# A change to a kernel

A Trainium2 kernel in Tile for eight cores. Each change is traced through the code before it is run; then its result is given, and at the end why.

## The inputs

From the reference program:

~~~python
D_MODEL = 1024
BATCH = 1
SEQ = 1024
DEPTH = 1
POOL_WIDTH = D_MODEL // 2
POOL_WINDOWS = (2, 4, 8, 16)
N_POOL_GROUPS = len(POOL_WINDOWS)
POOL_GROUP = POOL_WIDTH // N_POOL_GROUPS
SSD_HEAD_DIM = 64
SSD_INNER = D_MODEL
SSD_HEADS = SSD_INNER // SSD_HEAD_DIM
SSD_GROUPS = 2
SSD_HPG = SSD_HEADS // SSD_GROUPS
SSD_STATE = 128
CONV_WIDTH = 4
CHUNK = 128
CONV_CH = SSD_INNER + 2 * SSD_GROUPS * SSD_STATE
MIX_WIDTH = POOL_WIDTH + SSD_INNER
OFF_POOL = 0
OFF_Z = OFF_POOL + POOL_WIDTH
OFF_XBC = OFF_Z + SSD_INNER
OFF_DT = OFF_XBC + CONV_CH
IN_WIDTH = OFF_DT + SSD_HEADS
D_FF = 4 * D_MODEL
N_MOD = 6
EPS = 1e-5
kernel_name = "hybrid_pool_ssd_adaln_block"
_drawn_inputs = setup_float32
def setup_float32(seed: int = 0) -> dict:
    key = jax.random.key(0)
    ks = jax.random.split(key, 20)
    f32 = jnp.float32
    L = DEPTH
    x = jax.random.normal(ks[0], (BATCH, SEQ, D_MODEL), f32)
    c = jax.random.normal(ks[1], (BATCH, D_MODEL), f32)
    w_ada = jax.random.normal(ks[2], (L, D_MODEL, N_MOD * D_MODEL), f32) * D_MODEL ** -0.5
    b_ada = jax.random.normal(ks[3], (L, N_MOD * D_MODEL), f32) * 0.02
    g_mix = 1.0 + 0.02 * jax.random.normal(ks[4], (L, D_MODEL), f32)
    w_in = jax.random.normal(ks[5], (L, D_MODEL, IN_WIDTH), f32) * D_MODEL ** -0.5
    conv_w = jax.random.normal(ks[6], (L, CONV_WIDTH, CONV_CH), f32) * CONV_WIDTH ** -0.5
    conv_b = jax.random.normal(ks[7], (L, CONV_CH), f32) * 0.02
    dt0 = jnp.exp(jax.random.uniform(ks[8], (L, SSD_HEADS), f32, np.log(1e-3), np.log(1e-1)))
    dt_bias = dt0 + jnp.log(-jnp.expm1(-dt0))
    a_log = jnp.log(jax.random.uniform(ks[9], (L, SSD_HEADS), f32, 1.0, 16.0))
    d_skip = 1.0 + 0.1 * jax.random.normal(ks[10], (L, SSD_HEADS), f32)
    g_ssd = 1.0 + 0.02 * jax.random.normal(ks[11], (L, SSD_INNER), f32)
    w_pool = jax.random.normal(ks[12], (L, N_POOL_GROUPS, POOL_GROUP, POOL_GROUP), f32) * POOL_GROUP ** -0.5
    pool_scale = 1.0 + 0.1 * jax.random.normal(ks[13], (L, POOL_WIDTH), f32)
    w_out = jax.random.normal(ks[14], (L, MIX_WIDTH, D_MODEL), f32) * MIX_WIDTH ** -0.5
    g_mlp = 1.0 + 0.02 * jax.random.normal(ks[15], (L, D_MODEL), f32)
    w_up = jax.random.normal(ks[16], (L, D_MODEL, D_FF), f32) * D_MODEL ** -0.5
    w_down = jax.random.normal(ks[17], (L, D_FF, D_MODEL), f32) * D_FF ** -0.5
    g_final = 1.0 + 0.02 * jax.random.normal(ks[18], (D_MODEL,), f32)
    return {"x": x, "c": c, "w_ada": w_ada, "b_ada": b_ada, "g_mix": g_mix, "w_in": w_in,
            "conv_w": conv_w, "conv_b": conv_b, "dt_bias": dt_bias, "a_log": a_log,
            "d_skip": d_skip, "g_ssd": g_ssd, "w_pool": w_pool, "pool_scale": pool_scale,
            "w_out": w_out, "g_mlp": g_mlp, "w_up": w_up, "w_down": w_down, "g_final": g_final}
def setup_float32(seed=0):
    import zlib
    import numpy as np
    out = dict(_drawn_inputs(seed))
    spreads = {}
    factors = {'g_mix': 4.339,
     'conv_b': 6.597,
     'd_skip': 200.0,
     'g_ssd': 18.032,
     'g_mlp': 11.399,
     'g_final': 23.919,
     'pool_scale': 2.974}
    for name, (base, spread) in spreads.items():
        noise = np.random.default_rng([zlib.crc32(name.encode()), seed]).standard_normal(out[name].shape)
        drawn = base * np.exp(spread * noise) if base else spread * noise
        out[name] = __import__('jax').numpy.asarray(drawn.astype(out[name].dtype))
    for name, factor in factors.items():
        out[name] = (out[name] * factor).astype(out[name].dtype)
    return out
def setup_inputs():
    return {k: jnp.asarray(v).astype(jnp.bfloat16) for k, v in setup_float32(0).items()}
~~~

## The kernel

This version passes the check below. Parts that the changes do not touch are left out, as marked.

~~~python
import numpy as np
import ml_dtypes
import concourse.bass as bass
import concourse.tile as tile
from concourse import mybir
from concourse.libnrt import (
    PhysicalAddress,
    get_dma_mask_from_physical,
    logical_to_physical_core_id,
)
F32 = mybir.dt.float32
BF = mybir.dt.bfloat16
ALU = mybir.AluOpType
ACTF = mybir.ActivationFunctionType
EPS = 1e-5
GROUPS = [list(range(8))]
OFF_Z, OFF_XBC, OFF_DT = 512, 1536, 3072
HAL = 16
SYNC = mybir.DependencyInfo(mybir.DependencyClass.Sync, mybir.DependencyReason.DATA)
NEG = -1.0e30
def input_shard_spec():
    return {
        "w_ada": (None, ("core_a", "core_b", "hbm"), None),
        "c": (None, ("core_a", "core_b", "hbm")),
        "w_up": (None, None, ("core_b", "hbm")),
        "w_down": (None, ("core_b", "hbm"), None),
    }
def _tables():
    tab = np.zeros((8, 128, 80), np.float32)
    for c in range(8):
        tab[c, :, 0] = 0.0 if c == 0 else 1.0
        for g, w in enumerate((2, 4, 8, 16)):
            for l in range(16):
                tab[c, :, 1 + g * 16 + l] = w / min(l + 1, w) if c == 0 else 1.0
        for j in range(8):
            for i in range(8):
                tab[c, i, 65 + j] = 1.0 if j < i < c else 0.0
            tab[c, 8, 65 + j] = 0.0 if j < c else NEG
    return tab
def _phys(arm, rank):
    node = arm.logical - arm.logical % 8
    return logical_to_physical_core_id(node + rank, arm.node_id_4, trn_type="TRN2")
def kernel(tc, ins, outs):
    nc = tc.nc
    V, S, T, G, P = nc.vector, nc.scalar, nc.tensor, nc.gpsimd, nc.sync
# ... lines 46 to 58 left out
    with ExitStack() as es:
        pool = es.enter_context(tc.sbuf_pool(name="sb", bufs=1))
        psp = es.enter_context(tc.psum_pool(name="ps", bufs=8))
        def sb(shape, dt, name, tag=None):
            return pool.tile(shape, dt, name=name, tag=tag or name)
        def ps(shape, dt, name):
            return psp.tile(shape, dt, name=name, tag="ps")
        modr1 = sb([128, 8, 16], F32, "modr1")
        modr2 = sb([128, 8, 32], F32, "modr2")
        atr = sb([8, 2], F32, "atr")
        st_rx = sb([128, 8, 128], BF, "st_rx")
# ... lines 70 to 72 left out
        ROWS = ((0, 72), (72, 128))
        prt_in = [
            [sb([128, 8, b - a], BF, f"prt_in{w}{i}") for i in range(3)] for w, (a, b) in enumerate(ROWS)
        ]
        fin = [nc.dram_tensor(f"fin{w}", [8, b - a, 1024], BF) for w, (a, b) in enumerate(ROWS)]
        shared = [modr1, modr2, atr, st_rx, st_pr] + u2par + [rr_all] + prt_in[0] + prt_in[1] + fin
        cc = es.enter_context(
            tc.collective(replica_groups=GROUPS, shared_outs=[t[:] for t in shared], sems=31)
        )
        s_m1, s_m2, s_at, s_st = cc.sems[0:4]
        s_pr = cc.sems[13]
        s_rr, s_rrl = cc.sems[14:16]
# ... lines 85 to 91 left out
        def hold(load, dep):
            tc.add_manual_dep(load.ins, dep.ins.name, SYNC, reason="keep the DMA engines free")
# ... lines 94 to 112 left out
        S.dma_start(out=ident[:], in_=ident_d[:])
        ba = sb([48, 128], BF, "ba")
        S.dma_start(out=ba[:], in_=ins["b_ada"][0].rearrange("(a b) -> a b", a=48))
        wi_b = sb([128, 8, 256], BF, "wi_b")
        P.dma_start(out=wi_b[:, 0:3, :], in_=w_in[:, 0:3, OFF_XBC + 1024 : OFF_XBC + 1280])
        tab = sb([128, 80], F32, "tab")
        P.dma_start(out=tab[:], in_=tab_d[bass.ds(pid, 1), :, :].rearrange("o p c -> (o p) c"))
        wi_d = sb([128, 8, 16], BF, "wi_d")
        P.dma_start(out=wi_d[:], in_=w_in[:, :, OFF_DT:3088])
        wi_x = sb([128, 8, 1024], BF, "wi_x")
        ones = sb([128, 128], BF, "ones")
        G.memset(ones[:], 1.0)
        ones32 = sb([128, 128], F32, "ones32")
        G.memset(ones32[:], 1.0)
        A3 = sb([96, 128], BF, "A3")
        G.memset(A3[:], 0.0)
        pv_tx = sb([128, 8, 128], BF, "pv_tx")
        G.memset(pv_tx[:, 0, :], 0.0)
        vecs = sb([5, 1536], BF, "vecs")
        gmix = sb([1, 1024], BF, "gmix", tag="upw")
        dvec = sb([128, 3, 16], BF, "dvec")
        G.dma_start(out=vecs[1:5, :], in_=ins["conv_w"][0])
        G.dma_start(out=vecs[0:1, :], in_=ins["conv_b"][0:1, :])
        G.dma_start(out=gmix[:], in_=ins["g_mix"][0:1, :])
        G.dma_start(out=dvec[:, 0, :], in_=ins["dt_bias"][0:1, :].partition_broadcast(128))
        G.dma_start(out=dvec[:, 1, :], in_=ins["a_log"][0:1, :].partition_broadcast(128))
        vec3 = sb([3, 1536], BF, "vec3", tag="MT")
        V.memset(vec3[:, 1024:1536], 0.0)
        pwm = ps([128, 4, 128], F32, "pwm")
        def keep_busy(n):
            for _ in range(n):
                T.matmul(pwm[:], lhsT=wrm[:, 0:128], rhs=wrm[:, 0:128].unsqueeze(1).to_broadcast([128, 4, 128]), start=True, stop=True)
        keep_busy(7)
        eps = sb([128, 1], F32, "eps")
        V.memset(eps[:], EPS)
        cz = sb([128, 1], BF, "cz")
        cd = sb([128, 1], F32, "cd")
        V.tensor_scalar_add(cd[:], ce[:], 1.0)
        cr = sb([128, 1], F32, "cr")
        V.reciprocal(cr[:], cd[:])
        V.tensor_mul(cz[:], c_sb[:], cr[:])
        pm1 = ps([128, 16], F32, "pm1")
        for j in range(16):
            pm1_last = T.matmul(
                pm1[:, j : j + 1], lhsT=wa1[:, j * 128 : j * 128 + 128], rhs=cz[:], start=True, stop=True
            )
            if j == 7:
                keep_busy(1)
        keep_busy(3)
        ms1 = sb([128, 16], F32, "ms1", tag="ms2")
        V.tensor_copy(ms1[:], pm1[:])
        sq = sb([128, 1024], BF, "sq")
        ssx = sb([128, 1], F32, "ssx")
        ssx2 = sb([128, 1], F32, "ssx2")
        S.activation(sq[:, 0:640], x_sb[:, 0:640], ACTF.Square, accum_out=ssx[:])
        V.tensor_tensor_reduce(
            sq[:, 640:1024], x_sb[:, 640:1024], x_sb[:, 640:1024], 1.0 / 1024, EPS, ALU.mult, ALU.add, ssx2[:]
        )
        inc = cc.remote_dma_broadcast_einops(
            modr1[:], ms1[:], remote_sem=s_m1, repeat="R p c -> S p R c"
        )
        cc.wait_inc(s_m1, inc, acquire=[modr1[:]])
        wi_c = sb([128, 8, 256], BF, "wi_c")
        wi_p = sb([128, 8, 512], BF, "wi_p")
        wi_z = sb([128, 8, 1024], BF, "wi_z")
        ld = P.dma_start(out=wi_b[:, 3:8, :], in_=w_in[:, 3:8, OFF_XBC + 1024 : OFF_XBC + 1280])
        hold(ld, pm1_last)
        for i in range(4):
            ld = P.dma_start(
                out=wi_x[:, :, 256 * i : 256 * i + 256],
                in_=w_in[:, :, OFF_XBC + 256 * i : OFF_XBC + 256 * i + 256],
            )
            if i == 0:
                triu = sb([128, 128], F32, "triu")
                P.dma_start(out=triu[:], in_=triu_d[:])
                selp_sb = sb([96, 16], BF, "selp_sb")
                P.dma_start(out=selp_sb[:], in_=sel_d[:])
        P.dma_start(out=wi_c[:], in_=w_in[:, :, OFF_XBC + 1280 : OFF_XBC + 1536])
        P.dma_start(out=wi_z[:, :, 0:512], in_=w_in[:, :, OFF_Z : OFF_Z + 512])
        P.dma_start(out=dvec[:, 2, :], in_=ins["d_skip"][0:1, :].partition_broadcast(128))
        ident32 = sb([128, 128], F32, "ident32")
        P.dma_start(out=ident32[:], in_=ident32_d[:])
        P.dma_start(out=wi_p[:], in_=w_in[:, :, 0:512])
        wa2 = sb([128, 4096], BF, "wa2")
        P.dma_start(out=wa2[:, 0:2048], in_=w_ada[:, 2048:4096])
        P.dma_start(out=vec3[1:2, 0:1024], in_=ins["g_mlp"][0:1, :])
        P.dma_start(out=vec3[2:3, 0:1024], in_=ins["g_final"][:].unsqueeze(0))
        P.dma_start(out=vec3[0:1, 0:512], in_=ins["pool_scale"][0:1, :])
        P.dma_start(out=vec3[0:1, 512:1536], in_=ins["g_ssd"][0:1, :])
        maskneg = sb([128, 128], BF, "maskneg")
        P.dma_start(out=maskneg[:], in_=mask_d[:])
        def rstd(out, ss, n):
            S.activation(out, ss, ACTF.Ln, scale=1.0 / n, bias=eps[0 : out.shape[0], :])
            S.activation(out, out, ACTF.Exp, scale=-0.5)
        rx = sb([128, 1], F32, "rx")
        S.activation(rx[:], ssx[:], ACTF.Ln, scale=1.0 / 1024, bias=ssx2[:])
        S.activation(rx[:], rx[:], ACTF.Exp, scale=-0.5)
        pxH = ps([128, 8, 16], BF, "pxH")
        for t in range(8):
            T.transpose(pxH[:, t, :], xh_sb[:, t * 128 : t * 128 + 128], ident[0:16, 0:16])
        xhT = sb([128, 8, 16], BF, "xhT")
        V.tensor_copy(xhT[:], pxH[:])
        sqh = sb([128, 8, 16], BF, "sqh")
        V.tensor_mul(sqh[:], xhT[:], xhT[:])
        pv = ps([128, 12, 8], BF, "pv")
        for j in range(12):
            T.transpose(pv[:, j, 0:5], vecs[:, j * 128 : j * 128 + 128], ident[0:5, 0:5])
        for j in range(8):
            T.transpose(pv[:, j, 6:7], gmix[:, j * 128 : j * 128 + 128], ident[0:1, 0:1])
        pba = ps([128, 48], BF, "pba")
        T.transpose(pba[:], ba[:], ident[0:48, 0:48])
        phs = ps([128, 16], F32, "phs")
        for t in range(8):
            T.matmul(phs[:], lhsT=ones[:], rhs=sqh[:, t, :], start=t == 0, stop=t == 7)
        keep_busy(1)
        hw = sb([128, 12, 4], F32, "hw")
        S.mul(hw[:], pv[:, :, 1:5], 0.5)
        xn = sb([128, 1024], BF, "xn")
        V.tensor_scalar(xn[:], x_sb[:], rx[:], None, ALU.mult)
        vg = sb([128, 8], F32, "vg")
        V.tensor_copy(vg[:], pv[:, 0:8, 6])
        baT = sb([128, 48], F32, "baT")
        V.tensor_copy(baT[:], pba[:])
        rh = sb([128, 16], F32, "rh")
        rstd(rh[:], phs[:], 1024)
        V.tensor_scalar(rh[:], rh[:], tab[:, 0:1], None, ALU.mult)
        xnhT = sb([128, 8, 16], F32, "xnhT", tag="rr")
        V.tensor_tensor(xnhT[:], xhT[:], rh[:].unsqueeze(1).to_broadcast([128, 8, 16]), ALU.mult)
        pxT = [ps([128, 4, 128], BF, "pxT") for _ in range(2)]
        for t in range(8):
            T.transpose(pxT[t % 2][:, t // 2, :], xn[:, t * 128 : t * 128 + 128], ident[:])
        keep_busy(4)
        diag = sb([128, 12, 4, 128], BF, "diag", tag="diag")
        def mk_diag(j, eng):
            if eng == "g":
                G.tensor_tensor(
                    diag[:, j, :, :], ident[:].unsqueeze(1).to_broadcast([128, 4, 128]),
                    hw[:, j, :].unsqueeze(2).to_broadcast([128, 4, 128]), ALU.mult,
                )
                return
            for k in range(4):
                V.tensor_scalar(diag[:, j, k, :], ident[:], hw[:, j, k : k + 1], None, ALU.mult)
        for j in (8, 9, 0, 1, 2, 3, 4, 5, 6, 7):
            mk_diag(j, "g")
        sel = sb([96, 16, 128], BF, "sel")
        G.tensor_copy(sel[:], selp_sb[:].unsqueeze(2).to_broadcast([96, 16, 128]))
        xT = sb([128, 8, 128], BF, "xT")
        m1 = sb([128, 16], F32, "m1")
        V.tensor_reduce(m1[:], modr1[:].rearrange("p r c -> p c r"), mybir.AxisListType.X, ALU.add)
        V.tensor_add(m1[:], m1[:], baT[:, 0:16])
        sh1 = m1[:, 0:8]
        g1 = sb([128, 8], F32, "g1")
        V.scalar_tensor_tensor(g1[:], m1[:, 8:16], 1.0, vg[:], ALU.add, ALU.mult)
        uT = sb([128, 8, 144], BF, "uT")
        shm = sb([128, 8], F32, "shm")
        uh = sb([128, 8, 16], F32, "uh")
        def u_tile(t):
            if t % 2 == 0:
                V.tensor_scalar(
                    uT[:, t, 16:144], pxT[0][:, t // 2, :], g1[:, t : t + 1], sh1[:, t : t + 1],
                    ALU.mult, ALU.add,
                )
            else:
                S.activation(
                    uT[:, t, 16:144], pxT[1][:, t // 2, :], ACTF.Identity,
                    bias=sh1[:, t : t + 1], scale=g1[:, t : t + 1],
                )
        V.tensor_scalar(shm[:], sh1[:], tab[:, 0:1], None, ALU.mult)
        V.tensor_tensor(uh[:], xnhT[:], g1[:].unsqueeze(2).to_broadcast([128, 8, 16]), ALU.mult)
        V.tensor_tensor(
            uT[:, :, 0:16], uh[:], shm[:].unsqueeze(2).to_broadcast([128, 8, 16]), ALU.add
        )
        for t in range(8):
            u_tile(t)
        pdt = ps([128, 16], F32, "pdt")
        pb = [ps([128, 132], F32, "pb") for _ in range(2)]
        for i, t in enumerate((1, 3, 0, 5, 2, 7, 4, 6)):
            T.matmul(pdt[:], lhsT=uT[:, t, 16:144], rhs=wi_d[:, t, :], start=i == 0, stop=i == 7)
            for q in range(2):
                T.matmul(
                    pb[q][:], lhsT=wi_b[:, t, q * 128 : q * 128 + 128], rhs=uT[:, t, 12:144],
                    start=i == 0, stop=i == 7,
                )
        ub = sb([128, 12, 132], BF, "ub")
        def chan_proj(w, c0, n, dst, d0, h0, engs):
            for i in range(0, n, 2):
                p = ps([128, 2, 144 - h0], F32, "pcp")
                for q in range(2):
                    for t in range(8):
                        T.matmul(
                            p[:, q, :],
                            lhsT=w[:, t, c0 + (i + q) * 128 : c0 + (i + q) * 128 + 128],
                            rhs=uT[:, t, h0:144],
                            start=t == 0,
                            stop=t == 7,
                        )
                if engs[i // 2] == "v":
                    V.tensor_copy(dst[:, d0 + i : d0 + i + 2, :], p[:])
                else:
                    S.copy(dst[:, d0 + i : d0 + i + 2, :], p[:])
        V.tensor_copy(ub[:, 8, :], pb[0][:])
        S.copy(ub[:, 9, :], pb[1][:])
        dv = sb([128, 3, 16], F32, "dv")
        V.tensor_copy(dv[:, 0:2, :], dvec[:, 0:2, :])
        av = sb([128, 16], F32, "av")
        S.activation(av[:], dv[:, 1, :], ACTF.Exp)
        dtx = sb([128, 16], F32, "dtx")
        V.tensor_add(dtx[:], pdt[:], dv[:, 0, :])
        dab = sb([128, 16], F32, "dab")
        V.scalar_tensor_tensor(dab[:], dtx[:], -1.0, dtx[:], ALU.mult, ALU.max)
        dte = sb([128, 16], F32, "dte")
        S.activation(dte[:], dab[:], ACTF.Exp, scale=-1.0)
        dtl = sb([128, 16], F32, "dtl")
        S.activation(dtl[:], dte[:], ACTF.Ln, bias=1.0)
        cbh = sb([1, 1536], BF, "cbh", tag="cbh")
        V.tensor_scalar_mul(cbh[:], vecs[0:1, :], 0.5)
        dt = sb([128, 16], F32, "dt")
        V.scalar_tensor_tensor(dt[:], dtx[:], 0.0, dtl[:], ALU.max, ALU.add)
        da = sb([128, 16], F32, "da")
        V.scalar_tensor_tensor(da[:], dt[:], -1.0, av[:], ALU.mult, ALU.mult)
        for j in (10, 11):
            mk_diag(j, "v")
        chan_proj(wi_x, 0, 4, ub, 0, 12, "vs")
        pxr = ps([128, 8, 128], BF, "pxr")
        for t in range(8):
            T.transpose(pxr[:, t, :], x_sb[:, t * 128 : t * 128 + 128], ident[:])
        S.copy(xT[:], pxr[:])
        pac = ps([128, 48], F32, "pac")
        T.matmul(pac[:, 0:16], lhsT=triu[:], rhs=da[:], start=True, stop=True)
        T.matmul(pac[:, 16:32], lhsT=ones32[:], rhs=da[:], start=True, stop=True)
        acum = sb([128, 32], F32, "acum")
        V.tensor_copy(acum[:], pac[:, 0:32])
        inc_at = cc.remote_dma_broadcast_einops(
            atr[:], acum[0:1, 16:32], remote_sem=s_at, rearrange="R p (S c) -> S (R p) c"
        )
        cc.wait_inc(s_at, inc_at, acquire=[atr[:]])
        ds_ = sb([128, 16], F32, "ds_")
        V.tensor_sub(ds_[:], acum[:, 16:32], acum[:, 0:16])
        dec = sb([128, 16], F32, "dec")
        S.activation(dec[:], ds_[:], ACTF.Exp)
        ea = sb([128, 16], F32, "ea")
        S.activation(ea[:], acum[:, 0:16], ACTF.Exp)
        S.preload_act_table_set("exp_and_others")
        wdec = sb([128, 16], F32, "wdec")
        V.tensor_mul(wdec[:], dec[:], dt[:])
        def silu_from(p_ap, dst_ap, shape, name, scale=1.0):
            th = pool.tile(shape, F32, name="th_" + name, tag="th", bufs=4)
            S.activation(th[:], p_ap, ACTF.Tanh, scale=scale)
            V.scalar_tensor_tensor(dst_ap, th[:], 1.0, p_ap, ALU.add, ALU.mult)
        def conv_rows(j0, n, p):
            T.matmul(
                p[:], lhsT=ones[0:1, :], rhs=cbh[:, j0 * 128 : (j0 + n) * 128], start=True, stop=False,
                skip_group_check=True,
            )
            for j in range(n):
                for k in range(4):
                    T.matmul(
                        p[:, j * 128 : j * 128 + 128], lhsT=ub[:, j0 + j, 1 + k : 129 + k],
                        rhs=diag[:, j0 + j, k, :], start=False, stop=k == 3, skip_group_check=True,
                    )
        bcT = sb([128, 4, 128], BF, "bcT")
        def conv_cols(b):
            p = ps([128, 2, 128], F32, "pbc")
            for i in range(2):
                j = 8 + 2 * b + i
                T.matmul(
                    p[:, i, :], lhsT=cbh[:, j * 128 : j * 128 + 128], rhs=ones[0:1, :],
                    start=True, stop=False,
                )
                for k in range(4):
                    T.matmul(
                        p[:, i, :], lhsT=diag[:, j, k, :], rhs=ub[:, j, 1 + k : 129 + k],
                        start=False, stop=k == 3,
                    )
            silu_from(p[:], bcT[:, 2 * b : 2 * b + 2, :], [128, 2, 128], "bc")
        xs = sb([128, 1024], BF, "xs")
        xdec = sb([128, 1024], BF, "xdec")
        xdt = sb([128, 1024], BF, "xdt")
        st_sb = sb([128, 1024], BF, "st_sb")
        def hb(t16, g):
            return t16[:, g * 8 : g * 8 + 8].unsqueeze(2).to_broadcast([128, 8, 64])
        def h3(t, g):
            return t[:, g * 512 : g * 512 + 512].rearrange("p (r c) -> p r c", c=64)
# ... lines 396 to 407 left out
        for i in range(2):
# ... lines 409 to 412 left out
            V.tensor_tensor(
                xdec[:, c0 : c0 + 256].rearrange("p (r c) -> p r c", c=64),
                xs[:, c0 : c0 + 256].rearrange("p (r c) -> p r c", c=64),
                wdec[:, 8 + 4 * i : 12 + 4 * i].unsqueeze(2).to_broadcast([128, 4, 64]), ALU.mult,
            )
        pz = [ps([128, 512], F32, "pz") for _ in range(2)]
        def z_proj(g, k0, k1):
            for t in range(k0, k1):
                T.matmul(
                    pz[g][:], lhsT=uT[:, t, 16:144], rhs=wi_z[:, t, g * 512 : g * 512 + 512],
                    start=t == 0, stop=t == 7,
                )
# ... lines 425 to 433 left out
        st_ins = V.tensor_copy(st_sb[:, 768:1024], pst[2][:])
        inc_st = cc.remote_dma_broadcast_einops(
            st_rx[:], st_sb[:].rearrange("p (s f) -> p s f", s=8), remote_sem=s_st,
            rearrange="R p S f -> S p R f",
        )
        cc.wait_inc(s_st, inc_st, acquire=[st_rx[:]])
        V.tensor_tensor(h3(xdt, 1), h3(xs, 1), hb(dt, 1), ALU.mult)
        ld = P.dma_start(out=wi_z[:, :, 512:1024], in_=w_in[:, :, OFF_Z + 512 : OFF_Z + 1024])
        hold(ld, st_ins)
        wo = [sb([128, 12, 512], BF, f"wo{i}") for i in range(2)]
        w_out = ins["w_out"][0].rearrange("(t p) n -> p t n", p=128)
# ... lines 445 to 456 left out
        G.tensor_tensor(
            xsd[:].rearrange("p (r c) -> p r c", c=64), xs[:].rearrange("p (r c) -> p r c", c=64),
            dv2[:].unsqueeze(2).to_broadcast([128, 16, 64]), ALU.mult,
        )
        def z_out(g):
            silu_from(pz[g][:], zs[:, g * 512 : g * 512 + 512], [128, 512], "z", scale=0.5)
        rsel = sb([8, 8, 2], F32, "rsel")
        V.tensor_tensor(
            rsel[:], ident32[0:8, 0:8].unsqueeze(2).to_broadcast([8, 8, 2]),
            atr[:].unsqueeze(1).to_broadcast([8, 8, 2]), ALU.mult,
        )
        z_out(0)
        chan_proj(wi_c, 0, 2, ub, 10, 12, "s")
        pel = ps([128, 16], F32, "pel")
        T.matmul(
            pel[:], lhsT=ones32[0:8, :], rhs=rsel[:].rearrange("p a b -> p (a b)"), start=True, stop=True
        )
        edec = sb([128, 16], F32, "edec")
        S.activation(edec[:], pel[:], ACTF.Exp)
        sf = sb([128, 8, 128], F32, "sf")
        S.copy(pv_tx[:, 1, :], st_rx[:, 0, :])
        for c in range(1, 7):
            for h in range(2):
                sl = slice(64 * h, 64 * h + 64)
                st_last = V.scalar_tensor_tensor(
                    sf[:, c, sl] if c < 6 else pv_tx[:, 7, sl],
                    st_rx[:, 0, sl] if c == 1 else sf[:, c - 1, sl],
                    edec[:, 2 * c + h : 2 * c + h + 1], st_rx[:, c, sl], ALU.mult, ALU.add,
                )
            if c < 6:
                S.copy(pv_tx[:, c + 1, :], sf[:, c, :])
        inc_pr = cc.remote_dma_broadcast_einops(
            st_pr[:], pv_tx[:], remote_sem=s_pr, rearrange="R p S f -> S p R f"
        )
        cc.wait_inc(s_pr, inc_pr, acquire=[st_pr[:]])
        ld = P.dma_start(out=wa2[:, 3072:4096], in_=w_ada[:, 5120:6144])
        hold(ld, st_last)
        for a in range(2):
            P.dma_start(
                out=wo[0][:, 6 * a : 6 * a + 6, :],
                in_=w_out[:, 6 * a : 6 * a + 6, 0:512],
            )
        for a in range(2):
            P.dma_start(
                out=wo[1][:, 6 * a : 6 * a + 6, :],
                in_=w_out[:, 6 * a : 6 * a + 6, 512:1024],
            )
        up = sb([128, 4, 144], F32, "up", tag="sf")
        upw = sb([128, 4, 128], F32, "upw", tag="upw")
        for i in (0, 2):
            p = ps([128, 2, 144], F32, "pcp")
            for q in range(2):
                for t in range(8):
                    T.matmul(
                        p[:, q, :], lhsT=wi_p[:, t, (i + q) * 128 : (i + q) * 128 + 128], rhs=uT[:, t, :],
                        start=t == 0, stop=t == 7,
                    )
            S.copy(up[:, i : i + 2, :], p[:])
            for q in range(2):
                S.activation(
                    upw[:, i + q, :], p[:, q, 16:144], ACTF.Copy, scale=float((2, 4, 8, 16)[i + q])
                )
        pact = ps([16, 128], F32, "pact")
        T.matmul(pact[:], lhsT=da[:], rhs=triu[:], start=True, stop=True)
        V.tensor_copy(A3[0:16, :], pact[:])
        r3 = sb([96, 128], F32, "r3")
        V.tensor_tensor(r3[32:48, :], pact[:], A3[0:16, :], ALU.subtract)
        V.tensor_copy(A3[32:48, :], r3[32:48, :])
        V.tensor_tensor(r3[64:80, :], r3[32:48, :], A3[32:48, :], ALU.subtract)
        V.tensor_copy(A3[64:80, :], r3[64:80, :])
        nA3 = sb([96, 128], BF, "nA3")
        V.tensor_scalar_mul(nA3[:], A3[:], -1.0)
        pv3 = ps([128, 12, 4], BF, "pv3")
        for j in range(12):
            T.transpose(pv3[:, j, 0:3], vec3[:, j * 128 : j * 128 + 128], ident[0:3, 0:3])
        vT3 = sb([128, 12, 3], F32, "vT3")
        V.tensor_copy(vT3[:], pv3[:, :, 0:3])
        psw = sb([128, 4], F32, "psw")
        for g in range(4):
            V.tensor_scalar(psw[:, g : g + 1], vT3[:, g, 0:1], 1.0 / (2, 4, 8, 16)[g], None, ALU.mult)
        pv_ = nc.vector.partition_id()
        peer_rank = [
            (pv_ + 9 - 2 * (pv_ % 2)) % 8, ((pv_ + 2) % 4 + pv_ + 8 - pv_ % 4) % 8,
            (pv_ + 11 - 2 * (pv_ % 4)) % 8,
        ]
        conv_cols(1)
        z_proj(1, 0, 8)
        ymT = sb([128, 12, 128], BF, "ymT", tag="ymT")
        s2 = sb([128, 4, 144], F32, "s2", tag="cbh")
        s4 = sb([128, 4, 144], F32, "s4", tag="ub")
        pT = sb([128, 4, 128], BF, "pT")
        G.tensor_add(s2[:, :, 1:144], up[:, :, 1:144], up[:, :, 0:143])
        G.tensor_add(s4[:, 1:4, 3:144], s2[:, 1:4, 3:144], s2[:, 1:4, 1:142])
        G.tensor_add(s2[:, 2:4, 7:144], s4[:, 2:4, 7:144], s4[:, 2:4, 3:140])
        z_out(1)
        S.preload_act_table_set("natural_log_exp_and_others")
        pyo = [ps([128, 512], F32, "pyo") for _ in range(2)]
        for g in range(2):
            T.matmul(
                pyo[g][:], lhsT=bcT[:, 2 + g, :],
                rhs=st_pr[:, 4 * g : 4 * g + 4, :].rearrange("p a b -> p (a b)"), start=True, stop=True,
            )
            V.tensor_tensor(h3(yoe, g), pyo[g][:].rearrange("p (r c) -> p r c", c=64), hb(ea, g), ALU.mult)
        pm2 = ps([128, 32], F32, "pm2")
        for j in range(32):
            T.matmul(
                pm2[:, j : j + 1], lhsT=wa2[:, j * 128 : j * 128 + 128], rhs=cz[:], start=True, stop=True
            )
        ms2 = sb([128, 32], F32, "ms2")
        ms2_ins = V.tensor_copy(ms2[:], pm2[:])
        G.tensor_add(s4[:, 3, 15:144], s2[:, 3, 15:144], s2[:, 3, 7:136])
        for g, src in enumerate((s2, s4, s2, s4)):
            G.tensor_mul(src[:, g, 16:32], src[:, g, 16:32], tab[:, 1 + 16 * g : 17 + 16 * g])
            G.tensor_tensor(pT[:, g, :], src[:, g, 16:144], upw[:, g, :], ALU.subtract)
        inc2 = cc.remote_dma_broadcast_einops(
            modr2[:], ms2[:], remote_sem=s_m2, repeat="R p c -> S p R c"
        )
        cc.wait_inc(s_m2, inc2, acquire=[modr2[:]])
        for i in range(2):
            ld = P.dma_start(out=wu[:, :, 512 * i : 512 * i + 512], in_=w_up[:, :, 512 * i : 512 * i + 512])
            if i == 0:
                hold(ld, ms2_ins)
        P.dma_start(out=wd[:, 0:2, :], in_=w_down[:, 0:2, :])
        dcy = sb([128, 16, 128], BF, "dcy", tag="dcy")
        MT = sb([128, 16, 128], BF, "MT", tag="MT")
        sc = sb([128, 2, 128], BF, "sc")
        def seg(q):
            pseg = ps([128, 4, 128], F32, "pseg")
            T.matmul(
                pseg[:], lhsT=ident[:], rhs=maskneg[:].unsqueeze(1).to_broadcast([128, 4, 128]),
                start=True, stop=False, skip_group_check=True,
            )
            T.matmul(
                pseg[:], lhsT=nA3[:], rhs=sel[:, 4 * q : 4 * q + 4, :], start=False, stop=False,
                skip_group_check=True,
            )
            for r in range(4):
                T.matmul(
                    pseg[:, r, :], lhsT=sel[:, 4 * q + r, :], rhs=A3[:], start=False, stop=r == 3,
                    skip_group_check=True,
                )
            S.activation(dcy[:, 4 * q : 4 * q + 4, :], pseg[:], ACTF.Exp)
        def mt(q):
            V.tensor_tensor(
                MT[:, 4 * q : 4 * q + 4, :], dcy[:, 4 * q : 4 * q + 4, :],
                sc[:, q // 2, :].unsqueeze(1).to_broadcast([128, 4, 128]), ALU.mult,
            )
        psc = ps([128, 2, 128], F32, "psc")
        seg(0)
        for g in range(2):
            T.matmul(psc[:, g, :], lhsT=bcT[:, g, :], rhs=bcT[:, 2 + g, :], start=True, stop=True)
        S.copy(sc[:], psc[:])
        mt(0)
        seg(1)
        mt(1)
        seg(2)
        mt(2)
        seg(3)
        mt(3)
        pyd = [None, None]
        def ydiag(g):
            sl = slice(g * 512, g * 512 + 512)
            p = pyd[g] = ps([128, 512], F32, "pyd")
            for i, src in enumerate((xsd, yoe)):
                T.matmul(
                    p[:], lhsT=ident[:], rhs=src[:, sl], start=i == 0, stop=False, skip_group_check=True
                )
            for r in range(8):
                T.matmul(
                    p[:, r * 64 : r * 64 + 64], lhsT=MT[:, g * 8 + r, :],
                    rhs=xdt[:, (g * 8 + r) * 64 : (g * 8 + r) * 64 + 64], start=False, stop=True,
                    skip_group_check=True,
                )
        yn = sb([128, 1024], BF, "yn", tag="xn")
        ssy = sb([128, 2], F32, "ssy")
        ry = sb([128, 2], F32, "ry")
        yt = sb([128, 1024], F32, "yt", tag="h_a")
        def y_sum(g):
            sl = slice(g * 512, g * 512 + 512)
            V.scalar_tensor_tensor(yt[:, sl], pyd[g][:], 0.5, zs[:, sl], ALU.mult, ALU.mult)
            S.activation(sq[:, sl], yt[:, sl], ACTF.Square, accum_out=ssy[:, g : g + 1])
            rstd(ry[:, g : g + 1], ssy[:, g : g + 1], 512)
        def y_out(g):
            sl = slice(g * 512, g * 512 + 512)
            pyT = ps([128, 4, 128], BF, "pyT")
            for j in range(4):
                T.transpose(pyT[:, j, :], yn[:, g * 512 + j * 128 : g * 512 + j * 128 + 128], ident[:])
            V.tensor_tensor(
                ymT[:, 4 + 4 * g : 8 + 4 * g, :], pyT[:],
                vT3[:, 4 + 4 * g : 8 + 4 * g, 0].unsqueeze(2).to_broadcast([128, 4, 128]), ALU.mult,
            )
        ydiag(0)
        ppl = ps([128, 4, 128], F32, "ppl")
        for g in range(4):
            T.matmul(ppl[:, g, :], lhsT=wpool[:, g, :], rhs=pT[:, g, :], start=True, stop=True)
        ydiag(1)
        y_sum(0)
        V.tensor_tensor(ymT[:, 0:4, :], ppl[:], psw[:].unsqueeze(2).to_broadcast([128, 4, 128]), ALU.mult)
        y_sum(1)
        po = [ps([128, 2, 128], F32, "po") for _ in range(4)]
        for q in range(4):
            T.matmul(
                po[q][:], lhsT=wrm[0:1, 0:128], rhs=wrm[0:1, 0:128].unsqueeze(1).to_broadcast([1, 2, 128]), start=True, stop=False,
                skip_group_check=True,
            )
        def out_proj(q, k0, k1):
            for i in range(2):
                j = 2 * q + i
                for k in range(k0, k1):
                    T.matmul(
                        po[q][:, i, :], lhsT=wo[j // 4][:, k, (j % 4) * 128 : (j % 4) * 128 + 128],
                        rhs=ymT[:, k, :], start=False, stop=k == 11, skip_group_check=True,
                    )
        out_proj(0, 0, 4)
        out_proj(1, 0, 4)
        V.tensor_scalar(yn[:, 0:512], yt[:, 0:512], ry[:, 0:1], None, ALU.mult)
        gfd = sb([128, 8, 128], BF, "gfd", tag="xdt")
        for j in range(8):
            G.tensor_scalar(gfd[:, j, :], ident[:], vT3[:, j, 2:3], None, ALU.mult)
        y_out(0)
        for q in (2, 3):
            out_proj(q, 0, 4)
        V.tensor_scalar(yn[:, 512:1024], yt[:, 512:1024], ry[:, 1:2], None, ALU.mult)
        y_out(1)
        u2 = sb([128, 8, 132], BF, "u2")
        G.memset(u2[:, :, 128:132], 0.0)
        for q in range(4):
            out_proj(q, 4, 8)
        m2 = sb([128, 32], F32, "m2")
        V.tensor_reduce(m2[:], modr2[:].rearrange("p r c -> p c r"), mybir.AxisListType.X, ALU.add)
        V.tensor_add(m2[:], m2[:], baT[:, 16:48])
        gm, sh2 = m2[:, 0:8], m2[:, 8:16]
        g2 = sb([128, 8], F32, "g2")
        V.scalar_tensor_tensor(g2[:], m2[:, 16:24], 1.0, vT3[:, 0:8, 1], ALU.add, ALU.mult)
        gfc = sb([128, 8], BF, "gfc")
        V.tensor_copy(gfc[:], m2[:, 24:32])
        G.tensor_copy(u2[:, :, 128], sh2)
# ... lines 694 to 706 left out
        for j in range(8):
            T.matmul(
                pgf[j // 4][:, j % 4, :], lhsT=gfc[:, j : j + 1].to_broadcast([128, 128]), rhs=ident[:],
                start=True, stop=True,
            )
        gfb = sb([128, 1024], BF, "gfb", tag="y3")
        for i in range(2):
            S.copy(gfb[:, 512 * i : 512 * i + 512], pgf[i][:].rearrange("p a b -> p (a b)"))
        def send(src, cases, local):
            for arm in tc.SwitchCoreId([mybir.EngineType.Pool], n=256):
                me = arm.logical % 8
                for r, dst, sem in cases(me):
# ... lines 719 to 723 left out
                    cc.remote_dma_fused(
                        [
                            bass.RemoteDMATransfer(
                                dma_engine_mask=mask, srcs=[src], dsts=[dst],
                                alu_op=bass.HOSTGEN_ALU_COPY,
                            )
                        ],
                        local_sem=local,
                    )
                cc.wait_inc(local, 16 * len(cases(me)), acquire_for_writing=[src])
        send(u2[:], lambda me: [(me ^ i, u2par[i - 1][:], s_u2[i - 1]) for i in (1, 2, 3)], s_u2l)
        for i in range(3):
            cc.wait_inc(s_u2[i], 16, acquire=[u2par[i][:]])
        fo = sb([128, 8, 128], BF, "fo", tag="xs")
        fp = sb([128, 3, 8, 128], BF, "fp", tag="wo0")
        rr = sb([128, 128], F32, "rr")
        pu = [ps([128, 3, 132], F32, "pu") for _ in range(3)]
        T.matmul(
            pu[0][:], lhsT=wrm[0:1, 0:128], rhs=wrm[0:1, :].unsqueeze(1).to_broadcast([1, 3, 132]), start=True, stop=False,
            skip_group_check=True,
        )
# ... lines 745 to 750 left out
        for m in range(3, 8):
# ... lines 752 to 756 left out
            if m == 3:
                pss = ps([128, 128], F32, "pss")
                for j in range(8):
                    T.matmul(pss[:], lhsT=ones[:], rhs=sqb[:, j, :], start=j == 0, stop=j == 7)
                rstd(rr[:], pss[:], 1024)
        inc_rr = cc.remote_dma_broadcast_einops(
            rr_all[:], rr[:], remote_sem=s_rr, repeat="R p c -> S p R c", local_sem=s_rrl
        )
        cc.wait_inc(s_rr, inc_rr, acquire=[rr_all[:]])
        rr_peer = [rr_all[:, bass.ds(k, 1), :] for k in peer_rank]
        for k in (2, 4, 6):
            ld = P.dma_start(out=wd[:, k : k + 2, :], in_=w_down[:, k : k + 2, :])
            if k == 2:
                hold(ld, cc.last_trigger)
        bu = sb([128, 8], F32, "bu")
        def relu2(p, m0, n, r, dst):
            th = pool.tile([128, 4, 128], F32, name="rl", tag="th", bufs=4)
            t = th[:, 0:n, :]
            V.tensor_tensor(t, p, r.to_broadcast([128, n, 128]), ALU.mult)
            for m in range(n):
                S.activation(t[:, m, :], t[:, m, :], ACTF.Relu, bias=bu[:, m0 + m : m0 + m + 1])
            G.tensor_mul(dst[:, m0 : m0 + n, :], t, t)
# ... lines 779 to 781 left out
        for i in range(3):
            n = min(3, 8 - 3 * i)
            relu2(pu[i][:, 0:n, 0:128], 3 * i, n, rr[:].unsqueeze(1), fo)
        for i in range(3):
            for h in range(2):
# ... lines 787 to 797 left out
        cc.wait_inc(
            s_rrl, G.remote_dma_broadcast_local_sem_inc, acquire_for_writing=[rr[:]], block_collective=True
        )
        prt = sb([128, 3, 1024], BF, "prt", tag="wo1")
# ... lines 802 to 808 left out
        def peer(w, i):
# ... lines 810 to 824 left out
            send(dst, lambda me: [(me ^ (i + 1), prt_in[w][i][:], s_pt[w][i])], s_ptl[w][i])
            cc.wait_inc(s_pt[w][i], 16, acquire=[prt_in[w][i][:]])
        def own(w):
            a, b = ROWS[w]
# ... lines 829 to 850 left out
        def add(w, i):
            a, b = ROWS[w]
            V.tensor_add(h1[:, :, a:b], h1[:, :, a:b], prt_in[w][i][:])
# ... lines 854 to 879 left out
        def finish(w):
# ... lines 881 to 913 left out
            V.tensor_scalar(
                o[w][:, c : 2 * c], pO[1][:].rearrange("p a b -> p (a b)"), r_, None, ALU.mult
            )
        def collect(w):
# ... lines 918 to 926 left out
            def srcs(me):
                return [
                    (
                        o[1][64 * h : 64 * h + 56, :] if w else o[0][:, 512 * h : 512 * h + 512],
                        fin[w][me][:, 512 * h : 512 * h + 512],
                    )
                    for h in range(2)
                ]
            for arm in tc.SwitchCoreId(engines, n=256):
                me = arm.logical % 8
                if me == 0:
                    for h, (src, _) in enumerate(srcs(0)):
                        own_queue.dma_start(out=out_r[0, r0:r1, 512 * h : 512 * h + 512], in_=src)
                    for g, (a, b) in enumerate(groups):
                        n = 0
                        for r in range(a, b):
                            mask = get_dma_mask_from_physical(_phys(arm, r), arm.pa.phys)
                            n += bin(mask).count("1")
                        cc.wait_inc(s_fin[w][g], n, acquire=[fin[w][a:b]])
                        if w == 0:
                            for h in range(2):
# ... lines 948 to 951 left out
                else:
                    pd = _phys(arm, 0)
                    pa = PhysicalAddress.from_phys(pd)
                    mask = get_dma_mask_from_physical(arm.pa.phys, pd)
                    (g,) = [g for g, (a, b) in enumerate(groups) if a <= me < b]
                    bits = [i for i in range(16) if mask >> i & 1]
                    parts = srcs(me)
                    masks = [sum(1 << i for i in bits[h :: len(parts)]) for h in range(len(parts))]
                    cc.remote_dma_fused(
                        [
                            bass.RemoteDMATransfer(
                                dma_engine_mask=mask, srcs=[src],
                                dsts=[
                                    bass.Dst(dst, rid=arm.pa.rid, pnc=pa.pnc, write_sem=s_fin[w][g].sem)
                                ],
                                alu_op=bass.HOSTGEN_ALU_COPY,
                            )
                            for mask, (src, dst) in zip(masks, parts)
                        ],
                        local_sem=s_finl[w],
# ... lines 972 to 976 left out
        S.copy(hl[:, 0, :, :], h1[:, :, b0:128])
        V.tensor_tensor(hl[:, 1, :, :], h1[:, :, b0:128], hl[:, 0, :, :], ALU.subtract)
        peer(0, 1)
        peer(0, 2)
# ... lines 981 to 994 left out
~~~

## The check

Each version is built for the chip and then run in the instruction-level simulator with its race detector on. The run must end, and the outputs must be finite and agree with the reference within bounds. A version can fail by a data race, a semaphore race, a deadlock, NaN or inf, wrong values, a read of memory that it has not written, or a refusal by the build. The simulator fills memory that was never written with NaN and refuses most reads of bytes that still belong to an earlier tile. Tile gives a tile its slot at its first write; tiles of one tag take their slots in the order in which the code first writes them, while other ready work may be reordered; a deadlock over slots is found when the kernel is built.

## Change 1, to the kernel above

~~~diff
--- before.py
+++ after.py
@@ -235,9 +235,6 @@
         V.tensor_copy(baT[:], pba[:])
         rh = sb([128, 16], F32, "rh")
         rstd(rh[:], phs[:], 1024)
-        V.tensor_scalar(rh[:], rh[:], tab[:, 0:1], None, ALU.mult)
-        xnhT = sb([128, 8, 16], F32, "xnhT", tag="rr")
-        V.tensor_tensor(xnhT[:], xhT[:], rh[:].unsqueeze(1).to_broadcast([128, 8, 16]), ALU.mult)
         pxT = [ps([128, 4, 128], BF, "pxT") for _ in range(2)]
         for t in range(8):
             T.transpose(pxT[t % 2][:, t // 2, :], xn[:, t * 128 : t * 128 + 128], ident[:])
@@ -263,8 +260,12 @@
         sh1 = m1[:, 0:8]
         g1 = sb([128, 8], F32, "g1")
         V.scalar_tensor_tensor(g1[:], m1[:, 8:16], 1.0, vg[:], ALU.add, ALU.mult)
+        shm = sb([128, 8], F32, "shm")
+        V.tensor_scalar(shm[:], sh1[:], tab[:, 0:1], None, ALU.mult)
+        V.tensor_scalar(rh[:], rh[:], tab[:, 0:1], None, ALU.mult)
+        xnhT = sb([128, 8, 16], F32, "xnhT", tag="rr")
+        V.tensor_tensor(xnhT[:], xhT[:], rh[:].unsqueeze(1).to_broadcast([128, 8, 16]), ALU.mult)
         uT = sb([128, 8, 144], BF, "uT")
-        shm = sb([128, 8], F32, "shm")
         uh = sb([128, 8, 16], F32, "uh")
         def u_tile(t):
             if t % 2 == 0:
@@ -277,7 +278,6 @@
                     uT[:, t, 16:144], pxT[1][:, t // 2, :], ACTF.Identity,
                     bias=sh1[:, t : t + 1], scale=g1[:, t : t + 1],
                 )
-        V.tensor_scalar(shm[:], sh1[:], tab[:, 0:1], None, ALU.mult)
         V.tensor_tensor(uh[:], xnhT[:], g1[:].unsqueeze(2).to_broadcast([128, 8, 16]), ALU.mult)
         V.tensor_tensor(
             uT[:, :, 0:16], uh[:], shm[:].unsqueeze(2).to_broadcast([128, 8, 16]), ALU.add
@@ -572,10 +572,18 @@
             modr2[:], ms2[:], remote_sem=s_m2, repeat="R p c -> S p R c"
         )
         cc.wait_inc(s_m2, inc2, acquire=[modr2[:]])
+        G.tensor_add(s4[:, 3, 15:144], s2[:, 3, 15:144], s2[:, 3, 7:136])
+        for g, src in enumerate((s2, s4, s2, s4)):
+            G.tensor_mul(src[:, g, 16:32], src[:, g, 16:32], tab[:, 1 + 16 * g : 17 + 16 * g])
+            G.tensor_tensor(pT[:, g, :], src[:, g, 16:144], upw[:, g, :], ALU.subtract)
+        inc2 = cc.remote_dma_broadcast_einops(
+            modr2[:], ms2[:], remote_sem=s_m2, repeat="R p c -> S p R c"
+        )
+        cc.wait_inc(s_m2, inc2, acquire=[modr2[:]])
         for i in range(2):
             ld = P.dma_start(out=wu[:, :, 512 * i : 512 * i + 512], in_=w_up[:, :, 512 * i : 512 * i + 512])
             if i == 0:
-                hold(ld, ms2_ins)
+                hold(ld, cc.last_trigger)
         P.dma_start(out=wd[:, 0:2, :], in_=w_down[:, 0:2, :])
         dcy = sb([128, 16, 128], BF, "dcy", tag="dcy")
         MT = sb([128, 16, 128], BF, "MT", tag="MT")
~~~

### Trace

1. The hunks in order.
   - Hunk 1 removes the `rh` scaling by `tab[:, 0:1]`, the `xnhT` tile (tag "rr") and its product from before the `pxT` transposes.
   - Hunk 2 puts `shm`, the `rh` scaling and `xnhT` after `g1`, all on V.
   - Hunk 3 drops the old `shm` write.
   - Hunk 4 inserts, after the first `cc.wait_inc(s_m2, inc2, ...)`, a second copy of the G pooling block (`s4`, `s2`, `pT`, `upw`, `tab`) and a second broadcast of `ms2` into `modr2` on `s_m2` with a second wait. It also changes `hold(ld, ms2_ins)` to `hold(ld, cc.last_trigger)`.

2. Hunks 1 to 3: who writes what before the first read?
   - `rh` is written by `rstd(rh[:], phs[:], 1024)`, which stays earlier. `xhT` and `tab` are also earlier.
   - `sh1` is a view of `m1`, written by the reduce and add above.
   - `xnhT` is written before `uh` reads it, and `shm` before the `uT[:, :, 0:16]` add.
   - Each operand is the same as before and sits in SBUF on V, so the values are identical.

3. Tag "rr": `xnhT` shares it with `rr = sb([128, 128], F32, "rr")`, first written much later by `rstd(rr[:], pss[:], 1024)`. `xnhT` is still first written ahead of it and last read by `uh`. The slot order is kept, and this closes.

4. Is the pooling block now run twice? The diff context before the insertion is `modr2[:], ms2[:], remote_sem=s_m2`, then the wait. The lines above it, `G.tensor_add(s4[:, 3, 15:144], ...)` through the `pT` loop, are not removed. So both copies run.

5. The first copy, traced.
   - `s4[:,3]` is `s2[:,3]` plus its shift by 8.
   - For g=0, src=s2: `s2[:,0,16:32] *= tab[:, 1:17]`, then `pT[:,0] = s2 - upw`.
   - g=1 scales `s4[:,1]` with tab 17:33, g=2 scales `s2[:,2]` with 33:49, and g=3 scales `s4[:,3]` with 49:65.

6. The second copy.
   - `s4[:,3]` is recomputed from `s2[:,3]`, which the loop never scaled because g=3 uses s4. Group 3 therefore comes out unchanged.
   - Groups 0, 1 and 2 multiply columns 16:32 again.
   - The factor from `_tables` is `w / min(l + 1, w) if c == 0 else 1.0`. On ranks 1 to 7 it is 1.0, so the repeat changes nothing.
   - On rank 0, g=0 (w=2): l=0 factor 2, l=1 onward 1, so token 0 is scaled by 4 rather than 2.
   - On rank 0, g=1 (w=4): factors 4, 2, 4/3, 1, so tokens 0 to 2 get 16, 4, 16/9.
   - On rank 0, g=2 (w=8): factors 8, 4, 8/3, ..., 8/7, so tokens 0 to 6 get 64 at l=0.

7. Is the error large enough to see?
   - At token 0 the window sum is just u0, since the halo is zero on rank 0. The right pT is w·u0 − w·u0 = 0. With the repeat, group 2 gives 64·u0 − 8·u0 = 56·u0. After `psw` (1/8) that is 7·u0, where the right value is 0.
   - `pT` feeds `ppl`, `ymT[:, 0:4]` and `po`. `pool_scale` is enlarged by 2.974. Rank 0's first seven tokens would be wrong by multiples of the pooled signal. That is 7 of 1024 rows, and whether the bound catches it depends on the metric.

8. The second broadcast: does `s_m2` stay sound?
   - Each core broadcasts `modr2` twice from `ms2`. The first is waited with `cc.wait_inc(s_m2, inc2, acquire=[modr2[:]])`, and the second repeats the same wait.
   - Could a peer's second increments meet this core's first wait? A rank sends its second broadcast once its own first wait is over, at most, if the trigger is ordered after that wait at all. Rank A can have received all eight first contributions and send its second while rank B still waits for rank C's first.
   - B's semaphore then counts A twice and C not at all, reaching the first threshold without C's data. Nothing on the printed lines acknowledges B's receipt to A.
   - So different increments can meet one wait, on one shared semaphore.

9. Memory side of the same thing: A's second write into B's `modr2[:, A, :]` can land while B has acquired `modr2`. The only printed reader is `V.tensor_reduce(m2[:], modr2[:]...)`, after the second wait in the code. The two writes of A to one place also carry equal bytes, but nothing printed orders the second landing against B's first acquire. The DMA page of the Trainium skill states that two in-flight DMAs sharing a semaphore can fill each other's count, and that two DMAs are not ordered. That is the hazard here.

10. `hold(ld, cc.last_trigger)`: `cc.last_trigger` is used elsewhere with `hold` after a broadcast, so the handle is legal. It names the second broadcast's trigger, which does not depend on the `wu` load. No cycle appears. `ms2_ins` is merely unused.

11. Weighing. Two faults stand: the reuse of `s_m2` by a second unacknowledged broadcast, and the doubled edge factors on rank 0, certain in value. The race detector stops the run at `s_m2`, well before outputs are compared, so the semaphore race should be met first. Wrong values come next, and a data race on `modr2` is a lesser alternative.

Verdict before the run: it fails with a semaphore race (chance of passing: 3 in 100).

### Result

The version failed with a data race.

~~~text
concourse.bass_interp.WorkerRaceCondition: Worker process crashed during simulation: 1 (exit code 1), 2 (exit code 1), 4 (exit code 1), 5 (exit code 1), 6 (exit code 1), 7 (exit code 1), 8 (exit code 1)
Worker 1 raised bass_rust.RaceCondition: Multi-core race on modr2_101: prior op issued by core 2, current op issued by core 2 (detected on core 0)
WRITE(modr2_101) without proper synchronization with prior op WRITE(modr2_101) that updates collective_1_88 to 4, but this WRITE only waited on collective_1_88 >= 0.
Prior Instruction I-821 :  PL RemoteDMABroadcastHostgenTriggerAnt wait:S[DVE_88]>=85 out=[dt.float32@modr2_101_set:[[256, 128], [1, 256]]] in=[dt.float32@ms2_810_set:[[32, 128], [1, 32]]] contiguous_bytes=128 remote_sem=102 remote_sem_name=collective_1_88 local_sem_update=SyncUpdate(sync_type='semaphore', id=153, ant_name='DMAHOSTGEN1_88', update_mode='sem-add-imm', update_value=16, update_reg=None) src_stride_d=0 src_stride_i=262144 src_stride_j=0 dst_stride_s=128 dst_stride_i=262144 dst_stride_j=0 dim_i=128 dim_j=1 dst_shared=False cce=0 cce_dtype=0 replica_group_size=8 port_peer_only=False  [cut]
Current Instruction I-832 :  PL RemoteDMABroadcastHostgenTriggerAnt wait:S[DMAHOSTGEN1_88]>=32 out=[dt.float32@modr2_101_set:[[256, 128], [1, 256]]] in=[dt.float32@ms2_810_set:[[32, 128], [1, 32]]] contiguous_bytes=128 remote_sem=102 remote_sem_name=collective_1_88 local_sem_update=SyncUpdate(sync_type='semaphore', id=154, ant_name='DMAHOSTGEN2_88', update_mode='sem-add-imm', update_value=16, update_reg=None) src_stride_d=0 src_stride_i=262144 src_stride_j=0 dst_stride_s=128 dst_stride_i=262144 dst_stride_j=0 dim_i=128 dim_j=1 dst_shared=False cce=0 cce_dtype=0 replica_group_size=8 port_peer_o [cut]
Prior Instruction Traceback:
File "kernel.py", line 571, in kernel
inc2 = cc.remote_dma_broadcast_einops(
~~~

## Trying a fix

Step 9 found it: I-821 and I-832, both issued by core 2, write modr2_101 on core 0, the latter waiting on collective_1_88 only for >= 0. One broadcast must remain. Step 6's doubled factors need the repeated G block gone too.

~~~diff
--- before.py
+++ after.py
@@ -565,12 +565,4 @@
         ms2 = sb([128, 32], F32, "ms2")
         ms2_ins = V.tensor_copy(ms2[:], pm2[:])
-        G.tensor_add(s4[:, 3, 15:144], s2[:, 3, 15:144], s2[:, 3, 7:136])
-        for g, src in enumerate((s2, s4, s2, s4)):
-            G.tensor_mul(src[:, g, 16:32], src[:, g, 16:32], tab[:, 1 + 16 * g : 17 + 16 * g])
-            G.tensor_tensor(pT[:, g, :], src[:, g, 16:144], upw[:, g, :], ALU.subtract)
-        inc2 = cc.remote_dma_broadcast_einops(
-            modr2[:], ms2[:], remote_sem=s_m2, repeat="R p c -> S p R c"
-        )
-        cc.wait_inc(s_m2, inc2, acquire=[modr2[:]])
         G.tensor_add(s4[:, 3, 15:144], s2[:, 3, 15:144], s2[:, 3, 7:136])
         for g, src in enumerate((s2, s4, s2, s4)):
~~~

With one push per sender into modr2 and one announced count on s_m2, no second write can meet the first, and each edge factor is applied once. The moved rh, shm and xnhT lines keep their operands. The hold on cc.last_trigger stays and now names the only modr2 broadcast, which needs ms2 and not the wu load, so no cycle appears. The remaining risk is that new edge or a fault hidden behind the race; both look small. Chance of passing: 92 in 100.

The patched version passed the check.

The pass confirms that with one push into `modr2` the reported race is gone, and that the reordered V lines and `hold(ld, cc.last_trigger)` may stay; it was not run on a chip. This is a cure: it gives up only the repeated send and G block. No run tested the doubled factors or the moved lines alone. "Step 9 found it" claims too much: that step set the second landing against "B's first acquire", not against the first landing.

## Why change 1 failed

The lines at fault are the two copies of `inc2 = cc.remote_dma_broadcast_einops(...)`. Both push `ms2` into the same slots of `modr2` on every core.

The `cc.wait_inc` between them executes nothing. It holds this core's later accesses to `modr2`, but does not order a sender's second write after its first at each receiver. The second send does wait for `DMAHOSTGEN1_88`, the semaphore that I-821 names in its `local_sem_update`, but the detector does not accept that wait as order on the receiving core.

The deciding rule is the message's: a remote rewrite by another instruction must be ordered after the earlier write's increment. The kernel above passes because it sends once on `s_m2`.

The repeated G block is a separate fault by the code, with its values not run alone: core 0's edge factors of groups 0, 1 and 2 were applied twice, on a chip too.

For the reported race, both pushes carry equal bytes, nothing rewrites `ms2` between them, and the only printed reader follows both announcements (16 each, 32 in all).

On a chip this race does no harm by the printed code; only the checker objects.

The trace in hindsight. Step 8's race is not the one reported. It treated `cc.wait_inc(s_m2, inc2, acquire=[modr2[:]])` as a point where a core stops, and let a second send fill "the first threshold". No printed read of `modr2` lies between the two calls, so no early reader is held on 16 alone.

Step 9 had the right buffer and said the two writes of A go "to one place", but tested the second landing only against "B's first acquire". It never closed the pair of writes from one sender, which is the pair reported. Equal bytes do not satisfy the detector.

Step 11 then ranked the data race on `modr2` as "a lesser alternative" and stated that the run stops at `s_m2`; no step showed that.

Steps 4 to 6 hold: the doubled factors (4; 16, 4, 16/9; 64 at l=0) are right, and the patched version has no second copy. Steps 2, 3 and 10 also stand.

To carry over. When a change repeats a remote broadcast into the same destination, check first what orders the sender's second write after its first at each receiver; a default `cc.wait_inc` does not give that order.
